# A change to a kernel

A Trainium2 kernel in Tile for eight cores. Each change is traced through the code before it is run; then its result is given, and at the end why.

## The inputs

From the reference program:

~~~python
D_MODEL = 1024
BATCH = 1
SEQ = 1024
DEPTH = 1
GM_WIDTH = D_MODEL
GM_GROUPS = 8
GM_GROUP_DIM = GM_WIDTH // GM_GROUPS
GM_CHUNK = 128
SSM_D_INNER = 2 * D_MODEL
SSM_HEAD_DIM = 64
SSM_HEADS = SSM_D_INNER // SSM_HEAD_DIM
SSM_GROUPS = 8
SSM_HEADS_PER_GROUP = SSM_HEADS // SSM_GROUPS
SSM_STATE = 128
SSM_CONV = 4
SSM_CHUNK = 128
SSM_CONV_DIM = SSM_D_INNER + 2 * SSM_GROUPS * SSM_STATE
N_BRANCH = 2
SPLITS = (
    GM_WIDTH,
    2 * GM_WIDTH,
    3 * GM_WIDTH,
    3 * GM_WIDTH + SSM_D_INNER,
    3 * GM_WIDTH + SSM_D_INNER + SSM_CONV_DIM,
    3 * GM_WIDTH + SSM_D_INNER + SSM_CONV_DIM + SSM_HEADS,
    3 * GM_WIDTH + SSM_D_INNER + SSM_CONV_DIM + SSM_HEADS + D_MODEL,
)
N_IN = 3 * GM_WIDTH + SSM_D_INNER + SSM_CONV_DIM + SSM_HEADS + N_BRANCH * D_MODEL
EPS = 1e-6
kernel_name = "hybrid_gmlp_ssd_gated_merge"
_drawn_inputs = setup_float32
def setup_float32(seed: int = 0) -> dict:
    key = jax.random.key(0)
    ks = jax.random.split(key, 24)
    nrm = jax.random.normal
    L, D = DEPTH, D_MODEL
    dt0 = jnp.exp(jax.random.uniform(ks[10], (L, SSM_HEADS), minval=np.log(1e-3), maxval=np.log(1e-1)))
    return {
        "x": nrm(ks[0], (BATCH, SEQ, D), jnp.float32),
        "c": nrm(ks[1], (BATCH, D), jnp.float32),
        "ada_w": nrm(ks[2], (L, D, 3 * D), jnp.float32) * D ** -0.5,
        "ada_b": 0.01 * nrm(ks[3], (L, 3 * D), jnp.float32),
        "norm_w": 1.0 + 0.1 * nrm(ks[4], (L, D), jnp.float32),
        "w_in": nrm(ks[5], (L, D, N_IN), jnp.float32) * D ** -0.5,
        "gm_ln_w": 1.0 + 0.1 * nrm(ks[6], (L, GM_WIDTH), jnp.float32),
        "gm_ln_b": 0.01 * nrm(ks[7], (L, GM_WIDTH), jnp.float32),
        "gm_ws": nrm(ks[8], (L, GM_GROUPS, GM_CHUNK, GM_CHUNK), jnp.float32) * GM_CHUNK ** -0.5,
        "gm_bs": 1.0 + 0.1 * nrm(ks[9], (L, GM_GROUPS, GM_CHUNK), jnp.float32),
        "conv_w": nrm(ks[11], (L, SSM_CONV, SSM_CONV_DIM), jnp.float32) * SSM_CONV ** -0.5,
        "conv_b": 0.01 * nrm(ks[12], (L, SSM_CONV_DIM), jnp.float32),
        "dt_bias": dt0 + jnp.log(-jnp.expm1(-dt0)),
        "a_log": jnp.log(jax.random.uniform(ks[13], (L, SSM_HEADS), minval=1.0, maxval=16.0)),
        "d_skip": 1.0 + 0.1 * nrm(ks[14], (L, SSM_HEADS), jnp.float32),
        "ssm_norm_w": 1.0 + 0.1 * nrm(ks[15], (L, SSM_D_INNER), jnp.float32),
        "w_proj_a": nrm(ks[16], (L, GM_WIDTH, D), jnp.float32) * GM_WIDTH ** -0.5,
        "w_proj_b": nrm(ks[17], (L, SSM_D_INNER, D), jnp.float32) * SSM_D_INNER ** -0.5,
        "w_out": nrm(ks[18], (L, D, D), jnp.float32) * D ** -0.5,
        "final_norm_w": 1.0 + 0.1 * nrm(ks[19], (D,), jnp.float32),
    }
def setup_float32(seed=0):
    import zlib
    import numpy as np
    out = dict(_drawn_inputs(seed))
    spreads = {}
    factors = {'ada_b': 5.493,
     'gm_ln_w': 3.422,
     'gm_ln_b': 39.527,
     'conv_b': 24.003,
     'd_skip': 20.294,
     'gm_bs': 2.72}
    for name, (base, spread) in spreads.items():
        noise = np.random.default_rng([zlib.crc32(name.encode()), seed]).standard_normal(out[name].shape)
        drawn = base * np.exp(spread * noise) if base else spread * noise
        out[name] = __import__('jax').numpy.asarray(drawn.astype(out[name].dtype))
    for name, factor in factors.items():
        out[name] = (out[name] * factor).astype(out[name].dtype)
    return out
def setup_inputs():
    return {k: jnp.asarray(v).astype(jnp.bfloat16) for k, v in setup_float32(0).items()}
~~~

## The kernel

This version passes the check below. Parts that the changes do not touch are left out, as marked.

~~~python
import concourse.bass as bass
import concourse.tile as tile
from concourse import mybir
from concourse.libnrt import PhysicalAddress, get_dma_mask_from_physical, logical_to_physical_core_id
from concourse.masks import make_identity
A = mybir.AluOpType
F = mybir.ActivationFunctionType
bf = mybir.dt.bfloat16
f32 = mybir.dt.float32
def chip_core(arm, r):
    phys = logical_to_physical_core_id(arm.logical - arm.logical % 8 + r, arm.node_id_4)
    return PhysicalAddress.from_phys(phys, node_id=arm.node_id_4)
GRP = [list(range(8))]
R8 = ("core_a", "core_b", "hbm")
EPS = 1e-6
def input_shard_spec():
    return {
        "x": (None, R8, None),
        "gm_ln_w": (None, R8),
        "gm_ln_b": (None, R8),
        "gm_ws": (None, R8, None, None),
        "gm_bs": (None, R8, None),
        "dt_bias": (None, R8),
        "a_log": (None, R8),
        "d_skip": (None, R8),
        "ssm_norm_w": (None, R8),
    }
def kernel(tc, ins, outs):
    nc = tc.nc
    V, S, T, P = nc.vector, nc.scalar, nc.tensor, nc.gpsimd
    nc_allow = nc.allow_low_precision("bf16 operands, fp32 accumulation") if hasattr(nc, "allow_low_precision") else None
    x = ins["x"][0]
    w_in = ins["w_in"][0]
    out = outs[0][0]
    SY = nc.sync
    ET = mybir.EngineType
    ENG = {ET.PE, ET.Activation, ET.DVE, ET.Pool, ET.SP}
    def after(late, early, why):
        tc.add_manual_dep(late.ins, early.ins.name, mybir.DependencyInfo(mybir.DependencyClass.Sync, mybir.DependencyReason.DATA), reason=why)
    with tc.sbuf_pool(name="sb", bufs=1) as sb, tc.sbuf_pool(name="wk", bufs=2) as wk, tc.psum_pool(name="mmp", bufs=4) as mmp, tc.manual_schedule(engines=ENG):
        cn = sb.tile([16, 128], bf, name="cn")
        dtb = sb.tile([128, 3, 4], bf, name="dtb")
        xown = sb.tile([128, 1024], bf, name="xown")
        SY.dma_start(out=cn[0:8, :], in_=ins["c"][0].rearrange("(k p) -> k p", p=128))
        S.dma_start(out=dtb[:, 1, :], in_=ins["a_log"][:].to_broadcast([128, 4]))
        S.dma_start(out=xown[:], in_=x)
        S.dma_start(out=cn[8:16, :], in_=ins["norm_w"][0].rearrange("(k p) -> k p", p=128))
        pid = SY.partition_id()
        w_v = w_in.rearrange("(k p) c -> p k c", p=128)
        ada_v = ins["ada_w"][0].rearrange("(k p) n -> p k n", p=128)
        ada = sb.tile([128, 8, 384], bf, name="ada", tag="ada")
        adab = sb.tile([1, 384], bf, name="adab")
        SY.dma_start(out=ada[:, :, 0:256], in_=ada_v[:, :, bass.ds(pid * 256, 256)])
        SY.dma_start(out=adab[:, 0:256], in_=ins["ada_b"][:, bass.ds(pid * 256, 256)])
        w_xbc = sb.tile([128, 8, 512], bf, name="w_xbc", tag="wx")
        def wload(tile_ap, base, mul):
            return SY.dma_start(out=tile_ap, in_=w_v[:, :, bass.ds(pid * mul + base, tile_ap.shape[-1])])
        wload(w_xbc[:, :, 384:512], 8192, 128)
        wload(w_xbc[:, :, 256:384], 7168, 128)
        w_tok = sb.tile([128, 8, 388], bf, name="w_tok")
        w_cm = sb.tile([128, 4, 8, 128], bf, name="w_cm")
        warm = sb.tile([128, 512], bf, name="warm")
        V.memset(warm[:], 0.0)
        ident = sb.tile([128, 128], bf, name="ident")
        make_identity(nc, ident[:])
        id8 = sb.tile([8, 8], f32, name="id8")
        make_identity(nc, id8[:])
        mhalf = sb.tile([128, 8], f32, name="mhalf")
        P.memset(mhalf[:], -0.5)
        xbc = sb.tile([128, 4, 3 + 1024], bf, name="xbc", tag="xbc")
        P.memset(xbc[:, :, 0:3], 0.0)
        ones = sb.tile([128, 128], bf, name="ones")
        P.memset(ones[:], 1.0)
        U = sb.tile([128, 128], bf, name="U")
        P.affine_select(out=U[:], in_=ones[:], pattern=[[1, 128]], compare_op=A.is_ge, fill=0.0, base=0, channel_multiplier=-1)
        L = sb.tile([128, 128], bf, name="L")
        P.affine_select(out=L[:], in_=ones[:], pattern=[[-1, 128]], compare_op=A.is_gt, fill=0.0, base=0, channel_multiplier=1)
        hT = sb.tile([128, 4, 8, 2, 128], bf, name="hT", tag="big2")
        hown = sb.tile([128, 4, 2, 128], bf, name="hown")
        def ht(k, lo, hi):
            return hT[:, k // 2, lo:hi, k % 2, :]
        cvo = sb.tile([128, 4, 1024], bf, name="cvo")
        szt = sb.tile([128, 8, 256], bf, name="szt")
        vg = sb.tile([128, 8, 128], bf, name="vg", tag="vg")
        gu = sb.tile([128, 1024], bf, name="gu", tag="gux")
        ug = sb.tile([128, 1024], bf, name="ug")
        SA = sb.tile([128, 8, 1, 128], bf, name="SA")
        S1 = sb.tile([128, 8, 2, 128], bf, name="S1")
        S2 = sb.tile([128, 8, 2, 128], bf, name="S2")
        def mm(shape=(128, 512), dt_=f32):
            return mmp.tile(list(shape), dt_, name="mm")
        def rsq_a(src, scale, bias, n):
            tmp = wk.tile([128, 8], f32, name="rsq")
            V.tensor_scalar(tmp[:, 0:n], src, scale, bias, A.mult, A.add)
            return tmp
        def rsq_b(dst, tmp, n):
            P.tensor_tensor(dst, tmp[:, 0:n], mhalf[:, 0:n], A.pow)
        def gather(dst, src, pat):
            with tc.collective(replica_groups=GRP, shared_outs=[dst], sems=1) as cc:
                inc = cc.remote_dma_broadcast_einops(dst, src, remote_sem=cc.sems[0], repeat=pat)
                cc.wait_inc(cc.sems[0], inc, acquire=[dst])
        def a2a(dst, src):
            with tc.collective(replica_groups=GRP, shared_outs=[dst], sems=1) as cc:
                inc = cc.remote_dma_broadcast_einops(dst.rearrange("p r a t -> p r (a t)"), src.rearrange("p r a t -> p r (a t)"), remote_sem=cc.sems[0], rearrange="R P S F -> S P R F")
                cc.wait_inc(cc.sems[0], inc, acquire=[dst])
        def warmup(n):
            ps = mm()
            for _ in range(n):
                T.matmul(ps[:], lhsT=warm[:, 0:128], rhs=warm[:], start=True, stop=True)
        mrow = sb.tile([1, 256], f32, name="mrow")
        mall = sb.tile([8, 256], f32, name="mall")
        ccm = tc.collective(replica_groups=GRP, shared_outs=[mall[:], hT[:]], sems=5)
        cc = ccm.__enter__()
        aneg = sb.tile([128, 4], f32, name="aneg")
        S.activation(aneg[:], dtb[:, 1, :], F.Exp)
        warmup(6)
        cnp = mm((128, 1024), bf)
        T.transpose(cnp[:, 0:16], cn[:], ident[0:16, 0:16])
        cs = sb.tile([128, 8], bf, name="cs")
        S.activation(cs[:], cnp[:, 0:8], F.Silu)
        ss = sb.tile([128, 1], f32, name="ss")
        rst = sb.tile([128, 1], f32, name="rst")
        junk = wk.tile([128, 1024], bf, name="junkd", bufs=1)
        V.scalar_tensor_tensor(junk[:], xown[:], 1.0, xown[:], A.mult, A.mult, accum_out=ss[:])
        rsq_b(rst[:], rsq_a(ss[:], 1.0 / 1024, EPS, 1), 1)
        normw = sb.tile([128, 8], f32, name="normw")
        V.tensor_copy(normw[:], cnp[:, 8:16])
        xn = wk.tile([128, 1024], bf, name="xsn")
        V.tensor_scalar(xn[:], xown[:], rst[:], None, A.mult)
        warmup(3)
        mps = mm()
        for k in range(8):
            T.matmul(mps[0:1, 0:256], lhsT=cs[:, k:k + 1], rhs=ada[:, k, 0:256], start=(k == 0), stop=(k == 7))
        mr = V.tensor_tensor(mrow[:], mps[0:1, 0:256], adab[:, 0:256], A.add)
        inc = cc.remote_dma_broadcast_einops(mall[:], mrow[:], remote_sem=cc.sems[0], repeat="R p f -> S (R p) f")
        cc.wait_inc(cc.sems[0], inc, acquire=[mall[:]])
        pac = tc.psum_pool(name="pa", bufs=1)
        pa = pac.__enter__()
        xps = [pa.tile([128, 4, 128], bf, name=f"xps{q}") for q in range(2)]
        for k in range(8):
            T.transpose(xps[k % 2][:, k // 2, :], xn[:, k * 128:(k + 1) * 128], ident[:])
        warmup(3)
        mtp = pa.tile([128, 16], f32, name="mtp")
        for j in range(2):
            T.transpose(mtp[:, j:16:2], mall[:, j * 128:(j + 1) * 128], id8[:])
        warmup(10)
        amul = sb.tile([128, 8], f32, name="amul")
        shf = sb.tile([128, 8], f32, name="shf")
        V.scalar_tensor_tensor(amul[:], mtp[:, 8:16], 1.0, normw[:], A.add, A.mult)
        V.tensor_copy(shf[:], mtp[:, 0:8])
        incs = []
        for k in range(8):
            o, i = hown[:, k // 2, k % 2, :], xps[k % 2][:, k // 2, :]
            if k % 2:
                he = V.tensor_scalar(o, i, amul[:, k:k + 1], shf[:, k:k + 1], A.mult, A.add)
                p = k // 2
                incs.append(cc.remote_dma_broadcast_einops(hT[:, p].rearrange("p r a t -> p r (a t)"), hown[:, p].rearrange("p a t -> p (a t)"), remote_sem=cc.sems[1 + p], repeat="R p f -> S p R f"))
            else:
                S.activation(o, i, F.Identity, scale=amul[:, k:k + 1], bias=shf[:, k:k + 1])
        cwb = sb.tile([128, 4, 5], bf, name="cwb")
        cw_v = ins["conv_w"][0].rearrange("t c -> c t")
        cb_v = ins["conv_b"][:].rearrange("o c -> c o")
        def cwload(i):
            base, mul = ((0, 256), (128, 256), (2048, 128), (3072, 128))[i]
            a = SY.dma_start(out=cwb[:, i, 0:4], in_=cw_v[bass.ds(pid * mul + base, 128), :])
            SY.dma_start(out=cwb[:, i, 4:5], in_=cb_v[bass.ds(pid * mul + base, 128), :])
            return a
        ld = wload(w_xbc[:, :, 0:256], 5120, 256)
        after(ld, mr, "modulation row goes out first")
        after(cwload(3), he, "the normalized rows go out first")
        for i in (2, 0, 1):
            cwload(i)
        wload(w_tok[:, :, 384:388], 9216, 4)
        wload(w_tok[:, :, 256:384], 1024, 128)
        wload(w_cm[:, 0], 0, 128)
        for i, n in ((0, "dt_bias"), (2, "d_skip")):
            SY.dma_start(out=dtb[:, i, :], in_=ins[n][:].to_broadcast([128, 4]))
        wload(w_cm[:, 1], 2048, 128)
        gws = sb.tile([128, 128], bf, name="gws")
        SY.dma_start(out=gws[:], in_=ins["gm_ws"][0, 0])
        gbs = sb.tile([2, 128], bf, name="gbs")
        P.memset(gbs[:], 0.0)
        SY.dma_start(out=gbs[0:1, :], in_=ins["gm_bs"][0])
        onb = sb.tile([2, 128], bf, name="onb")
        P.memset(onb[:], 1.0)
        SY.dma_start(out=onb[1:2, :], in_=ins["gm_ln_b"][:])
        sel = sb.tile([128, 2], bf, name="sel")
        P.memset(sel[:], 1.0)
        P.memset(sel[:, 0:1], 0.0)
        lnwb = sb.tile([128, 128], bf, name="lnwb")
        SY.dma_start(out=lnwb[:], in_=ins["gm_ln_w"][:].to_broadcast([128, 128]))
# ... lines 192 to 194 left out
        SY.dma_start(out=ada[:, :, 256:384], in_=ada_v[:, :, bass.ds(pid * 128 + 2048, 128)])
        SY.dma_start(out=adab[:, 256:384], in_=ins["ada_b"][:, bass.ds(pid * 128 + 2048, 128)])
        snw = sb.tile([128, 2], bf, name="snw")
        SY.dma_start(out=snw[:], in_=ins["ssm_norm_w"][0].rearrange("(i p) -> p i", p=128))
        wpa = sb.tile([128, 8, 1024], bf, name="wpa")
        wpb = sb.tile([128, 16, 1024], bf, name="wpb")
        fnw = sb.tile([128, 1024], bf, name="fnw")
        def proj_cm(w_ap, h, ps):
            for k in range(8):
                T.matmul(ps[:], lhsT=w_ap(k), rhs=ht(k, h * 4, h * 4 + 4), start=(k == 0), stop=(k == 7))
        def xbc_proj(i, h):
            ps = mm()
            proj_cm(lambda k: w_xbc[:, k, i * 128:(i + 1) * 128], h, ps)
            return ps
        def xbc_evac(i, h, ps):
            S.activation(xbc[:, i, 3 + h * 512:3 + (h + 1) * 512], ps[:], F.Identity)
        caccs = {}
        def conv(i, h, eng):
# ... lines 213 to 215 left out
            if eng is P:
                acc = wk.tile([128, 512], bf, name="caccp")
                P.tensor_scalar(acc[:], tap(0), cwf[:, i, 0:1], cwf[:, i, 4:5], A.mult, A.add)
                for t in range(1, 4):
                    tm = wk.tile([128, 512], bf, name="ctmpp")
                    P.tensor_scalar(tm[:], tap(t), cwf[:, i, t:t + 1], 0.0, A.mult, A.add)
                    a2 = wk.tile([128, 512], bf, name="caccp")[:] if t < 3 else out_
# ... lines 223 to 225 left out
            c = [c0s.pop((i, h))] + [wk.tile([128, 512], bf, name=f"cv{t}", bufs=1) for t in (1, 2, 3)]
# ... lines 227 to 233 left out
        def ctap(i, h):
            c0 = wk.tile([128, 512], bf, name="cv0", bufs=3)
            S.activation(c0[:], xbc[:, i, h * 512:h * 512 + 512], F.Identity, scale=cwf[:, i, 0:1], bias=cwf[:, i, 4:5])
            c0s[(i, h)] = c0
        def csilu(i, h):
            o = cvo[:, i, h * 512:(h + 1) * 512]
            S.activation(o, o, F.Silu)
        def v_proj(p):
            ps = mm((128, 2, 132))
            for q in range(2):
                c = p * 2 + q
                for k in range(8):
                    T.matmul(ps[:, q, :], lhsT=hT[:, k // 2, c, k % 2, :], rhs=w_tok[:, k, 256:388], start=(k == 0), stop=(k == 7))
            return ps
        def v_evac(p, ps):
            S.activation(vg[:, p * 2:p * 2 + 2, :], ps[:, :, 0:128], F.Identity)
            V.tensor_tensor(dt[:, p * 2:p * 2 + 2, :], ps[:, :, 128:132], dtb[:, 0, :].unsqueeze(1).to_broadcast([128, 2, 4]), A.add)
        dt = sb.tile([128, 8, 4], f32, name="dt")
        cwf = sb.tile([128, 4, 5], f32, name="cwf")
        def xbc_k(i, ps, ks):
            for k in ks:
                T.matmul(ps[:], lhsT=w_xbc[:, k, i * 128:(i + 1) * 128], rhs=ht(k, 0, 4), start=(k == 0), stop=(k == 7))
        def arrived(p):
            cc.wait_inc(cc.sems[1 + p], incs[p], acquire=[hT[:, p]])
        first = (3, 2, 0, 1)
        xp = {}
# ... lines 260 to 306 left out
        wo = sb.tile([128, 8, 1024], bf, name="wo", tag="big1")
        wlist = [(dst, ins[src][0].rearrange("(k p) c -> p k c", p=128), i) for dst, src, n in ((wpa, "w_proj_a", 4), (wpb, "w_proj_b", 8), (wo, "w_out", 4)) for i in range(n)]
        def wbig(lo, hi):
            first = None
            for dst, v, i in wlist[lo:hi]:
                d = SY.dma_start(out=dst[:, i * 2:(i + 1) * 2, :], in_=v[:, i * 2:(i + 1) * 2, :])
                first = first or d
            return first
        wbig(0, 7)
        snf = sb.tile([128, 2], f32, name="snf")
        P.tensor_scalar(snf[:], snw[:], 0.5, 0.0, A.mult, A.add)
        dskc = sb.tile([128, 2], f32, name="dskc")
        P.tensor_copy(dskc[0:64, :], dtb[0:64, 2, 0:4:2])
        P.tensor_copy(dskc[64:128, :], dtb[64:128, 2, 1:4:2])
        dgd = sb.tile([128, 2, 128], bf, name="dgd")
        for i in range(2):
            P.tensor_scalar(dgd[:, i, :], ident[:], dskc[:, i:i + 1], 0.0, A.mult, A.add)
        adt = sb.tile([128, 8, 4], f32, name="adt")
        ahi = sb.tile([128, 8, 4], bf, name="ahi")
        alo = sb.tile([128, 8, 4], bf, name="alo")
# ... lines 327 to 335 left out
        bst = sb.tile([128, 8, 6], f32, name="bst")
        for h in range(2):
            S.activation(gu[:, h * 512:(h + 1) * 512], pu[h][:], F.Gelu_apprx_tanh)
        ecum = sb.tile([128, 3, 8, 4], f32, name="ecum")
        dte = sb.tile([128, 8, 4], bf, name="dte")
# ... lines 341 to 343 left out
        st32 = sb.tile([128, 256], f32, name="st32")
        X = {}
        def f_gz(h):
            def go():
                psz = mm()
                proj_cm(lambda k: w_cm[:, 1, k, :], h, psz)
                thg = wk.tile([128, 512], bf, name="thg", tag="caccp")
                def ea():
                    S.activation(thg[:], psz[:], F.Tanh, scale=0.5)
                def ed():
                    sl = slice(h * 512, (h + 1) * 512)
                    gz = wk.tile([128, 512], bf, name="gz", tag="ctmpp")
                    V.scalar_tensor_tensor(gz[:], thg[:], 1.0, psz[:], A.add, A.mult)
                    V.tensor_tensor(ug[:, sl], gu[:, sl], gz[:], A.mult)
                return ea, ed
            return go
        def f_sz(p):
            def go():
                psz = mm((128, 2, 256))
                for q in range(2):
                    c = p * 2 + q
                    for k in range(8):
                        T.matmul(psz[:, q, :], lhsT=hT[:, k // 2, c, k % 2, :], rhs=w_tok[:, k, 0:256], start=(k == 0), stop=(k == 7))
                thz = wk.tile([128, 2, 256], bf, name="thg", tag="caccp")
                def ea():
                    S.activation(thz[:], psz[:], F.Tanh, scale=0.5)
                def ed():
                    V.scalar_tensor_tensor(szt[:, p * 2:p * 2 + 2, :], thz[:], 1.0, psz[:], A.add, A.mult)
                return ea, ed
            return go
        def f_gate(g, h):
            def go():
                ps = mm()
                proj_cm(lambda k: w_cm[:, 2 + g, k, :], h, ps)
                def ea():
                    S.activation(S1[:, h * 4:(h + 1) * 4, g, :], ps[:].rearrange("p (c t) -> p c t", t=128), F.Tanh, scale=0.5)
                return ea, None
            return go
        def pre(k):
            tk = slice(k * 128, (k + 1) * 128)
            tp = X["tb"]
            for i in (2, 0, 1):
                T.transpose(tp[:, i * 128:(i + 1) * 128], cvo[:, i, tk], ident[:])
            cbp = X["sm"][:, 256:384]
            T.matmul(cbp, lhsT=cvo[:, 2, tk], rhs=cvo[:, 3, tk], start=True, stop=True)
            X[k] = dict(tp=tp, cbp=cbp)
        def la(k):
            La = wk.tile([128, 4, 128], bf, name="La", bufs=4)
            P.tensor_tensor(La[:], L[:].unsqueeze(1).to_broadcast([128, 4, 128]), ahi[:, k, :].unsqueeze(2).to_broadcast([128, 4, 128]), A.mult)
            return La
        def dif(k, La):
            d = pb.tile([128, 4, 128], f32, name="dif", tag="dif")
            for r in range(4):
                T.matmul(d[:, r, :], lhsT=La[:, r, :], rhs=U[:], start=True, stop=True)
            X[k]["dif"] = d
        def send_pe(i2):
            tp2 = mm((128, 256), bf)
            for i in range(2):
                T.transpose(tp2[:, i * 128:(i + 1) * 128], X[i2]["yn"][:, i * 128:(i + 1) * 128], ident[:])
            X[i2]["tp2"] = tp2
        def send_ev(i2):
            for i in range(2):
                S.activation(S2[:, i2, i, :], X[i2]["tp2"][:, i * 128:(i + 1) * 128], F.Identity, scale=snf[:, i:i + 1])
        def norm(c):
            yn = wk.tile([128, 256], bf, name="yn", bufs=3)
            S.activation(yn[:], X[c]["yz"][:], F.Identity, scale=X[c]["ry"][:])
            X[c]["yn"] = yn
        def y_pe(j, bank="yp"):
            xj = X[j]
            tj = slice(j * 128, (j + 1) * 128)
            if j < 7:
                xj["csp"] = X["sm"][:, 0:256]
                T.matmul(xj["csp"], lhsT=xj["btk"][:], rhs=xj["xdd"][:].rearrange("p r q -> p (r q)"), start=True, stop=True)
            yp = pb.tile([128, 512], f32, name="yp", tag=bank)
            for i in range(2):
                T.matmul(yp[:, i * 128:(i + 1) * 128], lhsT=cvo[:, i, tj], rhs=dgd[:, i, :], start=(i == 0), stop=False, skip_group_check=True)
            for r in range(4):
                T.matmul(yp[:, r * 64:(r + 1) * 64], lhsT=xj["M"][:, r, :], rhs=xj["xd"][:, r, :], start=False, stop=(j == 0 and r == 3), skip_group_check=True)
            if j > 0:
                T.matmul(yp[:, 256:512], lhsT=cvo[:, 3, tj], rhs=X[j - 1]["stb"][:], start=False, stop=True, skip_group_check=True)
            xj["yp"] = yp
        def y_dve(j):
            yp = X[j]["yp"]
            yz = wk.tile([128, 256], bf, name="yz", bufs=3)
            X[j]["yz"] = yz
            if j == 0:
                return (lambda: None, lambda: None, lambda: V.tensor_tensor(yz[:], yp[:, 0:256], szt[:, j, :], A.mult))
            t1 = wk.tile([128, 256], f32, name="t1", bufs=1)
            t2 = wk.tile([128, 256], bf, name="t2", bufs=1)
            return (lambda: V.tensor_tensor(r4(t1[:]), r4(yp[:, 256:512]), ecum[:, 0, j, :].unsqueeze(2).to_broadcast([128, 4, 64]), A.mult),
                    lambda: V.tensor_tensor(t2[:], t1[:], yp[:, 0:256], A.add),
                    lambda: V.tensor_tensor(yz[:], t2[:], szt[:, j, :], A.mult))
        def y_sq(j):
            junk2 = wk.tile([128, 256], bf, name="junk2", bufs=1)
            sy = wk.tile([128, 1], f32, name="sy")
            S.activation(junk2[:], X[j]["yz"][:], F.Square, scale=0.5, accum_out=sy[:])
            X[j]["sy"] = sy
        def y_rs(j):
            tq = rsq_a(X[j]["sy"][:], 1.0 / 256, EPS, 1)
            ry = wk.tile([128, 1], f32, name="ry", bufs=3)
            rsq_b(ry[:], tq, 1)
            X[j]["ry"] = ry
        def decay(j):
            if 0 < j < 7:
                P.tensor_tensor(r4(st32[:]), r4(st32[:]), ecum[:, 2, j, :].unsqueeze(2).to_broadcast([128, 4, 64]), A.mult)
        def slot(k, filler, fev, extra_pe=None, extra_dve=None):
            j = k - 1
            La = X["La", k]
            X["sm"] = pb.tile([128, 384], f32, name="sm")
            X["tb"] = pb.tile([128, 384], bf, name="tb")
# ... lines 454 to 463 left out
            E = wk.tile([128, 4, 128], bf, name="E")
            S.activation(E[:], X[k]["dif"][:], F.Exp)
            fa()
            xd = wk.tile([128, 4, 64], bf, name="xd")
            V.tensor_tensor(xd[:], r4(X[k]["tp"][:, 0:256]), dt[:, k, :].unsqueeze(2).to_broadcast([128, 4, 64]), A.mult)
            X[k]["xd"] = xd
            btk = wk.tile([128, 128], bf, name="btk")
            V.tensor_copy(btk[:], X[k]["tp"][:, 256:384])
            X[k]["btk"] = btk
            if 0 <= j < 7:
# ... lines 474 to 477 left out
                stb = wk.tile([128, 256], bf, name="stb")
                S.copy(stb[:], st32[:])
                X[j]["stb"] = stb
            xdd = wk.tile([128, 4, 64], bf, name="xdd")
# ... lines 482 to 488 left out
            cbm = wk.tile([128, 128], bf, name="cbm")
            M = wk.tile([128, 4, 128], bf, name="M")
# ... lines 491 to 509 left out
        grow = sb.tile([1, 128], bf, name="grow")
        gall = sb.tile([1, 8, 128], bf, name="gall")
        def gate_pe():
            X["gps"] = mm()
            for k in range(8):
                T.matmul(X["gps"][0:1, 0:128], lhsT=cs[:, k:k + 1], rhs=ada[:, k, 256:384], start=(k == 0), stop=(k == 7))
# ... lines 516 to 520 left out
        cum = pb.tile([128, 3, 32], f32, name="sm")
        for q, m in enumerate((U, L, ones)):
            T.matmul(cum[:, q, :], lhsT=m[:], rhs=ahi[:].rearrange("p a b -> p (a b)"), start=True, stop=False)
            T.matmul(cum[:, q, :], lhsT=m[:], rhs=alo[:].rearrange("p a b -> p (a b)"), start=False, stop=True)
        S.activation(ecum[:].rearrange("p q a b -> p q (a b)"), cum[:], F.Exp)
        for c in range(8):
            bl = V.bn_stats(bst[:, c, :], vg[:, c, :])
        after(wbig(7, 16), bl, "the statistics go out first")
        SY.dma_start(out=fnw[:], in_=ins["final_norm_w"][:].unsqueeze(0).to_broadcast([128, 1024]))
        bsa = sb.tile([128, 8, 48], f32, name="bsa")
        V.tensor_tensor(grow[:], X["gps"][0:1, 0:128], adab[:, 256:384], A.add)
        with tc.collective(replica_groups=GRP, shared_outs=[bsa[:], gall[:]], sems=2) as cc:
            inc = cc.remote_dma_broadcast_einops(bsa[:], bst[:].rearrange("p a b -> p (a b)"), remote_sem=cc.sems[0], repeat="R p f -> S p R f")
            inc2 = cc.remote_dma_broadcast_einops(gall[:], grow[:], remote_sem=cc.sems[1], repeat="R p f -> S p R f")
            cc.wait_inc(cc.sems[0], inc, acquire=[bsa[:]])
            cc.wait_inc(cc.sems[1], inc2, acquire=[gall[:]])
        V.tensor_copy(dte[:], ecum[:, 1])
        e2 = f_sz(0)()
        e1[0]()
        e1[1]()
        WT = sb.tile([128, 128], bf, name="WT")
        gbh = sb.tile([2, 128], bf, name="gbh")
        mv = sb.tile([128, 8, 2], f32, name="mv")
        rv = sb.tile([128, 8], f32, name="rv")
        nmr = sb.tile([128, 8], f32, name="nmr")
        vn = sb.tile([128, 8, 128], bf, name="vn")
        spp = {}
        def tpw():
            X["tpw"] = mm((128, 1024), bf)
            T.transpose(X["tpw"][:, 0:128], gws[:], ident[:])
        def ln_a():
            for c in range(8):
                V.bn_aggr(mv[:, c, :], bsa[:, :, c * 6:(c + 1) * 6])
            X["tv"] = rsq_a(mv[:, :, 1], 1.0, EPS, 8)
        def ln_r():
            rsq_b(rv[:], X["tv"], 8)
        def ln_w():
            V.scalar_tensor_tensor(WT[:], X["tpw"][:, 0:128], 0.5, U[:], A.mult, A.mult)
        def ln_n():
            V.scalar_tensor_tensor(nmr[:], mv[:, :, 0], -1.0, rv[:], A.mult, A.mult)
        def ln_b(cd, ca):
            for c in cd:
                V.tensor_scalar(vn[:, c, :], vg[:, c, :], mv[:, c, 0:1], rv[:, c:c + 1], A.subtract, A.mult)
            for c in ca:
                S.activation(vn[:, c, :], vg[:, c, :], F.Identity, scale=rv[:, c:c + 1], bias=nmr[:, c:c + 1])
        def wsum():
            X["ws"] = mm((2, 128))
            T.matmul(X["ws"][:], lhsT=sel[:], rhs=WT[:], start=True, stop=True)
        def ln_g():
            V.scalar_tensor_tensor(gbh[:], gbs[:], 0.5, X["ws"][:], A.mult, A.add)
        def ln_c(h):
            hs = slice(h * 4, h * 4 + 4)
            V.tensor_tensor(vn[:, hs, :], vn[:, hs, :], lnwb[:].unsqueeze(1).to_broadcast([128, 4, 128]), A.mult)
        def spatial_pe(h):
            ps = mm()
            T.matmul(ps[:], lhsT=onb[:], rhs=gbh[:].unsqueeze(1).to_broadcast([2, 4, 128]), start=True, stop=False, skip_group_check=True)
            for q in range(4):
                T.matmul(ps[:, q * 128:(q + 1) * 128], lhsT=vn[:, h * 4 + q, :], rhs=WT[:], start=False, stop=(q == 3), skip_group_check=True)
            spp[h] = ps
        def spatial_ev(h):
            V.tensor_tensor(SA[:, h * 4:(h + 1) * 4, 0, :], spp[h][:].rearrange("p (c t) -> p c t", t=128), ug[:, h * 512:(h + 1) * 512].rearrange("p (c t) -> p c t", t=128), A.mult)
        gateb = sb.tile([128, 1024], bf, name="gateb")
        RA = sb.tile([128, 8, 1, 128], bf, name="RA")
        R1 = sb.tile([128, 8, 2, 128], bf, name="R1", tag="ada")
        R2 = sb.tile([128, 8, 2, 128], bf, name="R2", tag="xbc")
        mg = sb.tile([128, 8, 128], bf, name="mg", tag="vg")
        def gate_bc(n):
            ps = mm()
            T.matmul(ps[:], lhsT=ones[0:1, :], rhs=gall[:, n * 4:(n + 1) * 4, :], start=True, stop=True)
            X["gb", n] = ps
        def gate_ev(n):
            S.activation(gateb[:, n * 512:(n + 1) * 512], X["gb", n][:], F.Identity, scale=0.5)
        def projA(half, js=range(4), pA=None):
            pA = pA or mm((128, 4, 128))
            for jj in js:
                j = half * 4 + jj
                for q in range(8):
                    T.matmul(pA[:, jj, :], lhsT=wpa[:, q, j * 128:(j + 1) * 128], rhs=RA[:, q, 0, :], start=(q == 0), stop=(q == 7))
            return pA
        mas = {}
        def projA_ev(half, pA):
            ma = wk.tile([128, 4, 128], f32, name="ma", tag="xsn")
            V.scalar_tensor_tensor(ma[:], R1[:, half * 4:half * 4 + 4, 0, :], 1.0, pA[:], A.add, A.mult)
            mas[half] = ma
        def seq(*fs):
            def go():
                for f in fs:
                    f()
            return go
        def fl(f, *a):
            return lambda: f(*a)
        ev = slot(0, f_gz(1), e2, extra_pe=tpw, extra_dve=ln_a)
        ev = slot(1, f_sz(1), ev, extra_dve=seq(ln_w, ln_r))
        ev = slot(2, f_gate(0, 0), ev, extra_pe=wsum, extra_dve=seq(ln_n, fl(ln_b, (0,), (1,))))
        ev = slot(3, f_sz(2), ev, extra_dve=seq(ln_g, fl(ln_b, (2, 3, 4), (5,)), fl(ln_c, 0)))
        ev = slot(4, f_gate(0, 1), ev, extra_pe=fl(spatial_pe, 0), extra_dve=seq(fl(ln_b, (6,), (7,)), fl(ln_c, 1), fl(spatial_ev, 0)))
        ev = slot(5, f_sz(3), ev, extra_pe=fl(spatial_pe, 1), extra_dve=fl(spatial_ev, 1))
        ev = slot(6, f_gate(1, 0), ev, extra_pe=fl(gate_bc, 0), extra_dve=seq(fl(a2a, RA[:], SA[:]), fl(gate_ev, 0)))
        X["sm"] = pb.tile([128, 384], f32, name="sm")
        X["tb"] = pb.tile([128, 384], bf, name="tb")
        pre(7)
        dif(7, X["La", 7])
        y_pe(6)
        gate_bc(1)
        send_pe(4)
        E = wk.tile([128, 4, 128], bf, name="E")
        S.activation(E[:], X[7]["dif"][:], F.Exp)
        xd = wk.tile([128, 4, 64], bf, name="xd")
        V.tensor_tensor(xd[:], r4(X[7]["tp"][:, 0:256]), dt[:, 7, :].unsqueeze(2).to_broadcast([128, 4, 64]), A.mult)
        X[7]["xd"] = xd
        V.tensor_tensor(st32[:], st32[:], X[6]["csp"], A.add)
        stb = wk.tile([128, 256], bf, name="stb")
        S.copy(stb[:], st32[:])
        X[6]["stb"] = stb
        cbm = wk.tile([128, 128], bf, name="cbm")
        V.tensor_tensor(cbm[:], X[7]["cbp"], U[:], A.mult)
        M = wk.tile([128, 4, 128], bf, name="M")
        X[7]["M"] = M
        V.tensor_tensor(M[:], E[:], cbm[:].unsqueeze(1).to_broadcast([128, 4, 128]), A.mult)
        for f in y_dve(6):
            f()
        norm(5)
        y_pe(7, "dif")
        evl = f_gate(1, 1)()
        send_pe(5)
        pA = {}
        pA[0] = projA(0, (0, 1))
        send_ev(4)
        ev[0]()
        y_sq(6)
        y_rs(6)
        for f in y_dve(7):
            f()
        gate_ev(1)
        y_sq(7)
        y_rs(7)
        send_ev(5)
        norm(6)
        send_pe(6)
        norm(7)
        send_pe(7)
        send_ev(6)
        for i in range(2):
            V.tensor_scalar(S2[:, 7, i, :], X[7]["tp2"][:, i * 128:(i + 1) * 128], snf[:, i:i + 1], None, A.mult)
        a2a(R2[:], S2[:])
        evl[0]()
        rt = sb.tile([128, 1], f32, name="rt")
        S.activation(rt[:], mhalf[:, 0:1], F.Sqrt, scale=-1.0)
        projA(0, (2, 3), pA[0])
        pA[1] = projA(1)
        for k in range(8):
            V.tensor_tensor(wo[:, k, :], wo[:, k, :], gateb[:], A.mult)
        a2a(R1[:], S1[:])
        projA_ev(0, pA[0])
        projA_ev(1, pA[1])
        pb_.__exit__(None, None, None)
        poc = tc.psum_pool(name="po", bufs=1)
        po = poc.__enter__()
        xf = sb.tile([128, 1024], bf, name="xf", tag="gux")
        so = sb.tile([128, 5], f32, name="so")
        for qt in range(4):
            pB = mm((128, 2, 128))
            for jj in range(2):
                j = qt * 2 + jj
                for q in range(16):
                    T.matmul(pB[:, jj, :], lhsT=wpb[:, q, j * 128:(j + 1) * 128], rhs=R2[:, q // 2, q % 2, :], start=(q == 0), stop=(q == 15))
            mb = wk.tile([128, 2, 128], f32, name="mb", tag="cv0", bufs=3)
            V.scalar_tensor_tensor(mb[:], R1[:, qt * 2:qt * 2 + 2, 1, :], 1.0, pB[:], A.add, A.mult)
            V.tensor_tensor(mg[:, qt * 2:qt * 2 + 2, :], mas[qt // 2][:, qt % 2 * 2:qt % 2 * 2 + 2, :], mb[:], A.add)
        fall = sb.tile([128, 8, 1024], bf, name="fall", tag="big2")
        ccm = tc.collective(replica_groups=GRP, shared_outs=[fall[:]], sems=6)
        cc = ccm.__enter__()
        cuts = (0, 256, 512, 768, 896, 1024)
        pos = [po.tile([128, 256], f32, name=f"pos{n}") for n in range(4)] + [mm((128, 128))]
        def wout(n, ks):
            for k in ks:
                T.matmul(pos[n][:, 0:cuts[n + 1] - cuts[n]], lhsT=mg[:, k, :], rhs=wo[:, k, cuts[n]:cuts[n + 1]], start=False, stop=(k == 7), skip_group_check=True)
        def wres(n):
            T.matmul(pos[n][:, 0:cuts[n + 1] - cuts[n]], lhsT=ident[:], rhs=xown[:, cuts[n]:cuts[n + 1]], start=True, stop=False, skip_group_check=True)
        s3 = sb.tile([128, 1], f32, name="s3")
        def wsq(n):
            w = cuts[n + 1] - cuts[n]
            junk3 = wk.tile([128, 256], bf, name="junk3", tag="junk2", bufs=1)
            S.activation(junk3[:, 0:w], pos[n][:, 0:w], F.Square, accum_out=so[:, n:n + 1])
        def wxf(n):
            V.tensor_tensor(xf[:, cuts[n]:cuts[n + 1]], pos[n][:, 0:cuts[n + 1] - cuts[n]], fnw[:, cuts[n]:cuts[n + 1]], A.mult)
# ... lines 707 to 717 left out
        V.tensor_reduce(out=s3[:], in_=so[:, 0:4], axis=mybir.AxisListType.X, op=A.add)
        V.tensor_scalar(s3[:], s3[:], 1024 * EPS, 1.0 / 1024, A.add, A.mult)
        S.activation(rt[:], so[:, 4:5], F.Sqrt, scale=1.0 / 1024, bias=s3[:])
        wxf(4)
        ro = sb.tile([128, 1], f32, name="ro")
        V.reciprocal(ro[:], rt[:])
        fin = [sb.tile([128, 512], bf, name=f"fin{h}") for h in range(2)]
        for h in range(2):
            V.tensor_scalar(fin[h][:], xf[:, h * 512:(h + 1) * 512], ro[:], None, A.mult)
        parts = ((1,), (2, 3), (4, 5, 6, 7))
        for arm in tc.SwitchCoreId([ET.Pool, ET.SP]):
            rank = arm.logical % 8
            root = chip_core(arm, 0)
            if rank:
                g = [rank in p for p in parts].index(True)
                for h in range(2):
                    cc.remote_dma(fall[:, rank, h * 512:(h + 1) * 512], fin[h][:], remote_sem=cc.sems[h * 3 + g], pid=root.pnc, routing_id=root.rid, dma_engine_mask=get_dma_mask_from_physical(arm.pa.phys, root.phys))
            else:
                for h in range(2):
                    SY.dma_start(out=out[0:128, h * 512:(h + 1) * 512], in_=fin[h][:])
                cc.wait_entry_barrier(synchronizes=[fall[:]])
                for h in range(2):
                    for g, p in enumerate(parts):
                        n = sum(get_dma_mask_from_physical(chip_core(arm, r).phys, root.phys).bit_count() for r in p)
                        blk = fall[:, p[0]:p[-1] + 1, h * 512:(h + 1) * 512]
                        cc.wait_inc(cc.sems[h * 3 + g], n, acquire=[blk])
                        SY.dma_start(out=out[p[0] * 128:(p[-1] + 1) * 128, h * 512:(h + 1) * 512].rearrange("(r p) f -> p r f", p=128), in_=blk)
        ccm.__exit__(None, None, None)
        poc.__exit__(None, None, None)
~~~

## The check

Each version is built for the chip and then run in the instruction-level simulator with its race detector on. The run must end, and the outputs must be finite and agree with the reference within bounds. A version can fail by a data race, a semaphore race, a deadlock, NaN or inf, wrong values, a read of memory that it has not written, or a refusal by the build. The simulator fills memory that was never written with NaN and refuses most reads of bytes that still belong to an earlier tile. Tile gives a tile its slot at its first write; tiles of one tag take their slots in the order in which the code first writes them, while other ready work may be reordered; a deadlock over slots is found when the kernel is built.

## Change 1, to the kernel above

~~~diff
--- before.py
+++ after.py
@@ -37,15 +37,16 @@
     ENG = {ET.PE, ET.Activation, ET.DVE, ET.Pool, ET.SP}
     def after(late, early, why):
         tc.add_manual_dep(late.ins, early.ins.name, mybir.DependencyInfo(mybir.DependencyClass.Sync, mybir.DependencyReason.DATA), reason=why)
-    with tc.sbuf_pool(name="sb", bufs=1) as sb, tc.sbuf_pool(name="wk", bufs=2) as wk, tc.psum_pool(name="mmp", bufs=4) as mmp, tc.manual_schedule(engines=ENG):
-        cn = sb.tile([16, 128], bf, name="cn")
+    with tc.sbuf_pool(name="sb", bufs=1) as sb, tc.sbuf_pool(name="wk", bufs=2) as wk, tc.tile_pool(name="dr", bufs=1, space=bass.MemoryType.DRAM) as dr, tc.psum_pool(name="mmp", bufs=4) as mmp, tc.manual_schedule(engines=ENG):
+        cn = sb.tile([8, 128], bf, name="cn")
+        nw = sb.tile([8, 128], bf, name="nw")
         dtb = sb.tile([128, 3, 4], bf, name="dtb")
         xown = sb.tile([128, 1024], bf, name="xown")
-        SY.dma_start(out=cn[0:8, :], in_=ins["c"][0].rearrange("(k p) -> k p", p=128))
+        pid = SY.partition_id()
+        S.dma_start(out=xown[:], in_=x)
+        S.dma_start(out=cn[:], in_=ins["c"][0].rearrange("(k p) -> k p", p=128))
+        S.dma_start(out=nw[:], in_=ins["norm_w"][0].rearrange("(k p) -> k p", p=128))
         S.dma_start(out=dtb[:, 1, :], in_=ins["a_log"][:].to_broadcast([128, 4]))
-        S.dma_start(out=xown[:], in_=x)
-        S.dma_start(out=cn[8:16, :], in_=ins["norm_w"][0].rearrange("(k p) -> k p", p=128))
-        pid = SY.partition_id()
         w_v = w_in.rearrange("(k p) c -> p k c", p=128)
         ada_v = ins["ada_w"][0].rearrange("(k p) n -> p k n", p=128)
         ada = sb.tile([128, 8, 384], bf, name="ada", tag="ada")
@@ -111,20 +112,18 @@
         mall = sb.tile([8, 256], f32, name="mall")
         ccm = tc.collective(replica_groups=GRP, shared_outs=[mall[:], hT[:]], sems=5)
         cc = ccm.__enter__()
+        warmup(6)
+        cnp = mm((128, 1024), bf)
+        T.transpose(cnp[:, 0:8], cn[:], ident[0:8, 0:8])
+        cs = sb.tile([128, 8], bf, name="cs")
+        S.activation(cs[:], cnp[:, 0:8], F.Silu)
         aneg = sb.tile([128, 4], f32, name="aneg")
         S.activation(aneg[:], dtb[:, 1, :], F.Exp)
-        warmup(6)
-        cnp = mm((128, 1024), bf)
-        T.transpose(cnp[:, 0:16], cn[:], ident[0:16, 0:16])
-        cs = sb.tile([128, 8], bf, name="cs")
-        S.activation(cs[:], cnp[:, 0:8], F.Silu)
         ss = sb.tile([128, 1], f32, name="ss")
         rst = sb.tile([128, 1], f32, name="rst")
         junk = wk.tile([128, 1024], bf, name="junkd", bufs=1)
         V.scalar_tensor_tensor(junk[:], xown[:], 1.0, xown[:], A.mult, A.mult, accum_out=ss[:])
         rsq_b(rst[:], rsq_a(ss[:], 1.0 / 1024, EPS, 1), 1)
-        normw = sb.tile([128, 8], f32, name="normw")
-        V.tensor_copy(normw[:], cnp[:, 8:16])
         xn = wk.tile([128, 1024], bf, name="xsn")
         V.tensor_scalar(xn[:], xown[:], rst[:], None, A.mult)
         warmup(3)
@@ -136,6 +135,10 @@
         cc.wait_inc(cc.sems[0], inc, acquire=[mall[:]])
         pac = tc.psum_pool(name="pa", bufs=1)
         pa = pac.__enter__()
+        nwp = pa.tile([128, 1024], bf, name="nwp")
+        T.transpose(nwp[:, 0:8], nw[:], ident[0:8, 0:8])
+        normw = sb.tile([128, 8], f32, name="normw")
+        V.tensor_copy(normw[:], nwp[:, 0:8])
         xps = [pa.tile([128, 4, 128], bf, name=f"xps{q}") for q in range(2)]
         for k in range(8):
             T.transpose(xps[k % 2][:, k // 2, :], xn[:, k * 128:(k + 1) * 128], ident[:])
@@ -157,6 +160,8 @@
                 incs.append(cc.remote_dma_broadcast_einops(hT[:, p].rearrange("p r a t -> p r (a t)"), hown[:, p].rearrange("p a t -> p (a t)"), remote_sem=cc.sems[1 + p], repeat="R p f -> S p R f"))
             else:
                 S.activation(o, i, F.Identity, scale=amul[:, k:k + 1], bias=shf[:, k:k + 1])
+        pre_silu = sb.tile([128, 1], f32, name="pre_silu")
+        S.activation(pre_silu[:], mhalf[:, 0:1], F.Silu)
         cwb = sb.tile([128, 4, 5], bf, name="cwb")
         cw_v = ins["conv_w"][0].rearrange("t c -> c t")
         cb_v = ins["conv_b"][:].rearrange("o c -> c o")
@@ -165,11 +170,13 @@
             a = SY.dma_start(out=cwb[:, i, 0:4], in_=cw_v[bass.ds(pid * mul + base, 128), :])
             SY.dma_start(out=cwb[:, i, 4:5], in_=cb_v[bass.ds(pid * mul + base, 128), :])
             return a
-        ld = wload(w_xbc[:, :, 0:256], 5120, 256)
-        after(ld, mr, "modulation row goes out first")
+        xs_v = w_v[:, :, bass.ds(pid * 256 + 5120, 256)]
+        after(SY.dma_start(out=w_xbc[:, 0:4, 0:256], in_=xs_v[:, 0:4]), mr, "modulation row goes out first")
         after(cwload(3), he, "the normalized rows go out first")
-        for i in (2, 0, 1):
-            cwload(i)
+        cwload(2)
+        SY.dma_start(out=w_xbc[:, 4:8, 0:256], in_=xs_v[:, 4:8])
+        cwload(0)
+        cwload(1)
         wload(w_tok[:, :, 384:388], 9216, 4)
         wload(w_tok[:, :, 256:384], 1024, 128)
         wload(w_cm[:, 0], 0, 128)
@@ -429,7 +436,7 @@
             if j == 0:
                 return (lambda: None, lambda: None, lambda: V.tensor_tensor(yz[:], yp[:, 0:256], szt[:, j, :], A.mult))
             t1 = wk.tile([128, 256], f32, name="t1", bufs=1)
-            t2 = wk.tile([128, 256], bf, name="t2", bufs=1)
+            t2 = wk.tile([128, 256], bf, name="t2", bufs=2)
             return (lambda: V.tensor_tensor(r4(t1[:]), r4(yp[:, 256:512]), ecum[:, 0, j, :].unsqueeze(2).to_broadcast([128, 4, 64]), A.mult),
                     lambda: V.tensor_tensor(t2[:], t1[:], yp[:, 0:256], A.add),
                     lambda: V.tensor_tensor(yz[:], t2[:], szt[:, j, :], A.mult))
@@ -529,11 +536,16 @@
         SY.dma_start(out=fnw[:], in_=ins["final_norm_w"][:].unsqueeze(0).to_broadcast([128, 1024]))
         bsa = sb.tile([128, 8, 48], f32, name="bsa")
         V.tensor_tensor(grow[:], X["gps"][0:1, 0:128], adab[:, 256:384], A.add)
+        V.tensor_scalar(grow[:], grow[:], 0.5, None, A.mult)
         with tc.collective(replica_groups=GRP, shared_outs=[bsa[:], gall[:]], sems=2) as cc:
             inc = cc.remote_dma_broadcast_einops(bsa[:], bst[:].rearrange("p a b -> p (a b)"), remote_sem=cc.sems[0], repeat="R p f -> S p R f")
             inc2 = cc.remote_dma_broadcast_einops(gall[:], grow[:], remote_sem=cc.sems[1], repeat="R p f -> S p R f")
             cc.wait_inc(cc.sems[0], inc, acquire=[bsa[:]])
             cc.wait_inc(cc.sems[1], inc2, acquire=[gall[:]])
+        gateb = sb.tile([128, 1024], bf, name="gateb")
+        gdr = dr.tile([1, 1024], bf, name="gdr")
+        SY.dma_start(out=gdr[:], in_=gall[:].rearrange("o r f -> o (r f)"))
+        SY.dma_start(out=gateb[:], in_=gdr[:].to_broadcast([128, 1024]))
         V.tensor_copy(dte[:], ecum[:, 1])
         e2 = f_sz(0)()
         e1[0]()
@@ -579,17 +591,10 @@
             spp[h] = ps
         def spatial_ev(h):
             V.tensor_tensor(SA[:, h * 4:(h + 1) * 4, 0, :], spp[h][:].rearrange("p (c t) -> p c t", t=128), ug[:, h * 512:(h + 1) * 512].rearrange("p (c t) -> p c t", t=128), A.mult)
-        gateb = sb.tile([128, 1024], bf, name="gateb")
         RA = sb.tile([128, 8, 1, 128], bf, name="RA")
         R1 = sb.tile([128, 8, 2, 128], bf, name="R1", tag="ada")
         R2 = sb.tile([128, 8, 2, 128], bf, name="R2", tag="xbc")
         mg = sb.tile([128, 8, 128], bf, name="mg", tag="vg")
-        def gate_bc(n):
-            ps = mm()
-            T.matmul(ps[:], lhsT=ones[0:1, :], rhs=gall[:, n * 4:(n + 1) * 4, :], start=True, stop=True)
-            X["gb", n] = ps
-        def gate_ev(n):
-            S.activation(gateb[:, n * 512:(n + 1) * 512], X["gb", n][:], F.Identity, scale=0.5)
         def projA(half, js=range(4), pA=None):
             pA = pA or mm((128, 4, 128))
             for jj in js:
@@ -615,13 +620,13 @@
         ev = slot(3, f_sz(2), ev, extra_dve=seq(ln_g, fl(ln_b, (2, 3, 4), (5,)), fl(ln_c, 0)))
         ev = slot(4, f_gate(0, 1), ev, extra_pe=fl(spatial_pe, 0), extra_dve=seq(fl(ln_b, (6,), (7,)), fl(ln_c, 1), fl(spatial_ev, 0)))
         ev = slot(5, f_sz(3), ev, extra_pe=fl(spatial_pe, 1), extra_dve=fl(spatial_ev, 1))
-        ev = slot(6, f_gate(1, 0), ev, extra_pe=fl(gate_bc, 0), extra_dve=seq(fl(a2a, RA[:], SA[:]), fl(gate_ev, 0)))
+        szed = ev[1]
+        ev = slot(6, f_gate(1, 0), (ev[0], None), extra_dve=fl(a2a, RA[:], SA[:]))
         X["sm"] = pb.tile([128, 384], f32, name="sm")
         X["tb"] = pb.tile([128, 384], bf, name="tb")
         pre(7)
         dif(7, X["La", 7])
         y_pe(6)
-        gate_bc(1)
         send_pe(4)
         E = wk.tile([128, 4, 128], bf, name="E")
         S.activation(E[:], X[7]["dif"][:], F.Exp)
@@ -637,36 +642,51 @@
         M = wk.tile([128, 4, 128], bf, name="M")
         X[7]["M"] = M
         V.tensor_tensor(M[:], E[:], cbm[:].unsqueeze(1).to_broadcast([128, 4, 128]), A.mult)
-        for f in y_dve(6):
-            f()
+        y6 = y_dve(6)
+        y6[0]()
+        y6[1]()
         norm(5)
         y_pe(7, "dif")
         evl = f_gate(1, 1)()
         send_pe(5)
         pA = {}
-        pA[0] = projA(0, (0, 1))
+        pA[0] = projA(0, (0, 1, 2))
+        szed()
+        y7 = y_dve(7)
+        y7[0]()
+        y7[1]()
+        y6[2]()
+        y7[2]()
+        cc2 = tc.collective(replica_groups=GRP, shared_outs=[R2[:]], sems=1)
+        cx2 = cc2.__enter__()
+        sy2 = sb.tile([128, 2], f32, name="sy2")
+        ry2 = sb.tile([128, 2], f32, name="ry2")
         send_ev(4)
         ev[0]()
-        y_sq(6)
-        y_rs(6)
-        for f in y_dve(7):
-            f()
-        gate_ev(1)
-        y_sq(7)
-        y_rs(7)
+        for j in (6, 7):
+            junk2 = wk.tile([128, 256], bf, name="junk2", bufs=1)
+            S.activation(junk2[:], X[j]["yz"][:], F.Square, scale=0.5, accum_out=sy2[:, j - 6:j - 5])
+        rsq_b(ry2[:], rsq_a(sy2[:], 1.0 / 256, EPS, 2), 2)
         send_ev(5)
-        norm(6)
+        for j, eng in ((6, S), (7, V)):
+            yn = wk.tile([128, 256], bf, name="yn", bufs=3)
+            if j == 6:
+                S.activation(yn[:], X[j]["yz"][:], F.Identity, scale=ry2[:, 0:1])
+            else:
+                V.tensor_scalar(yn[:], X[j]["yz"][:], ry2[:, 1:2], None, A.mult)
+            X[j]["yn"] = yn
+        send_pe(7)
         send_pe(6)
-        norm(7)
-        send_pe(7)
         send_ev(6)
         for i in range(2):
             V.tensor_scalar(S2[:, 7, i, :], X[7]["tp2"][:, i * 128:(i + 1) * 128], snf[:, i:i + 1], None, A.mult)
-        a2a(R2[:], S2[:])
+        inc = cx2.remote_dma_broadcast_einops(R2[:].rearrange("p r a t -> p r (a t)"), S2[:].rearrange("p r a t -> p r (a t)"), remote_sem=cx2.sems[0], rearrange="R P S F -> S P R F")
+        cx2.wait_inc(cx2.sems[0], inc, acquire=[R2[:]])
+        cc2.__exit__(None, None, None)
         evl[0]()
         rt = sb.tile([128, 1], f32, name="rt")
         S.activation(rt[:], mhalf[:, 0:1], F.Sqrt, scale=-1.0)
-        projA(0, (2, 3), pA[0])
+        projA(0, (3,), pA[0])
         pA[1] = projA(1)
         for k in range(8):
             V.tensor_tensor(wo[:, k, :], wo[:, k, :], gateb[:], A.mult)
@@ -688,7 +708,7 @@
             V.scalar_tensor_tensor(mb[:], R1[:, qt * 2:qt * 2 + 2, 1, :], 1.0, pB[:], A.add, A.mult)
             V.tensor_tensor(mg[:, qt * 2:qt * 2 + 2, :], mas[qt // 2][:, qt % 2 * 2:qt % 2 * 2 + 2, :], mb[:], A.add)
         fall = sb.tile([128, 8, 1024], bf, name="fall", tag="big2")
-        ccm = tc.collective(replica_groups=GRP, shared_outs=[fall[:]], sems=6)
+        ccm = tc.collective(replica_groups=GRP, shared_outs=[fall[:]], sems=8)
         cc = ccm.__enter__()
         cuts = (0, 256, 512, 768, 896, 1024)
         pos = [po.tile([128, 256], f32, name=f"pos{n}") for n in range(4)] + [mm((128, 128))]
@@ -724,23 +744,23 @@
         fin = [sb.tile([128, 512], bf, name=f"fin{h}") for h in range(2)]
         for h in range(2):
             V.tensor_scalar(fin[h][:], xf[:, h * 512:(h + 1) * 512], ro[:], None, A.mult)
-        parts = ((1,), (2, 3), (4, 5, 6, 7))
-        for arm in tc.SwitchCoreId([ET.Pool, ET.SP]):
+        parts = ((1,), (2, 3), (4, 5), (6, 7))
+        for arm in tc.SwitchCoreId([ET.Pool, ET.SP, ET.Activation]):
             rank = arm.logical % 8
             root = chip_core(arm, 0)
             if rank:
                 g = [rank in p for p in parts].index(True)
                 for h in range(2):
-                    cc.remote_dma(fall[:, rank, h * 512:(h + 1) * 512], fin[h][:], remote_sem=cc.sems[h * 3 + g], pid=root.pnc, routing_id=root.rid, dma_engine_mask=get_dma_mask_from_physical(arm.pa.phys, root.phys))
+                    cc.remote_dma(fall[:, rank, h * 512:(h + 1) * 512], fin[h][:], remote_sem=cc.sems[h * 4 + g], pid=root.pnc, routing_id=root.rid, dma_engine_mask=get_dma_mask_from_physical(arm.pa.phys, root.phys))
             else:
-                for h in range(2):
-                    SY.dma_start(out=out[0:128, h * 512:(h + 1) * 512], in_=fin[h][:])
+                for h, eng in ((0, SY), (1, S)):
+                    eng.dma_start(out=out[0:128, h * 512:(h + 1) * 512], in_=fin[h][:])
                 cc.wait_entry_barrier(synchronizes=[fall[:]])
-                for h in range(2):
+                for h, eng in ((0, SY), (1, S)):
                     for g, p in enumerate(parts):
                         n = sum(get_dma_mask_from_physical(chip_core(arm, r).phys, root.phys).bit_count() for r in p)
                         blk = fall[:, p[0]:p[-1] + 1, h * 512:(h + 1) * 512]
-                        cc.wait_inc(cc.sems[h * 3 + g], n, acquire=[blk])
-                        SY.dma_start(out=out[p[0] * 128:(p[-1] + 1) * 128, h * 512:(h + 1) * 512].rearrange("(r p) f -> p r f", p=128), in_=blk)
+                        cc.wait_inc(cc.sems[h * 4 + g], n, acquire=[blk])
+                        eng.dma_start(out=out[p[0] * 128:(p[-1] + 1) * 128, h * 512:(h + 1) * 512].rearrange("(r p) f -> p r f", p=128), in_=blk)
         ccm.__exit__(None, None, None)
         poc.__exit__(None, None, None)
~~~

### Trace

1. The diff, in order.
 - Pool line: new DRAM pool `dr`. `cn` shrinks to [8,128] and a new `nw` [8,128] takes `norm_w`. The `c` load moves to `S`, and `pid` is read earlier.
 - Start: `warmup(6)` and the `cn` transpose come before `aneg`. `normw` now comes from a new PSUM tile `nwp` in pool `pa`.
 - `pre_silu`, a 4-byte tile, is added.
 - The `w_xbc[:, :, 0:256]` load is split by k into 0:4 and 4:8.
 - `t2` gets two slots.
 - Gate: `grow` is halved on V. `gateb` is filled by SBUF to DRAM `gdr` to SBUF, and `gate_bc`/`gate_ev` go.
 - Slot 6: `szed = ev[1]` is postponed.
 - Tail: new order of `y6`/`y7`, `sy2`/`ry2`, `send_pe(7)` before `send_pe(6)`, the R2 exchange opened by hand, and `projA` cut as (0,1,2) and (3,).
 - End: 8 semaphores, four groups, half the output on ACT.

2. Start. `cn[:]` is [8,128] against `ident[0:8, 0:8]`, giving [128,8] bf16 in `cnp[:, 0:8]`. Silu reads exactly those 8 columns. The old reader of `cnp[:, 8:16]` is removed. `nw` is fully loaded with 8 rows, and `nwp[:, 0:8]` is written before `V.tensor_copy(normw[:], nwp[:, 0:8])`. An even count of bf16 elements from column 0 keeps the two-byte transpose pairs aligned, as the Trainium skill's PSUM page requires. On V, the `normw` copy precedes `amul`, its only printed reader.

3. Does `nwp` fit in PSUM? `mmp` holds 4 banks. `pa` prints `nwp` (1024 × 2 = 2048 bytes, one bank), `xps0`, `xps1`, `mtp`: 4 banks. The sum is 8 of 8. Later `pb` prints tags `sm`, `tb`, `dif`, `yp`, also 4, which leaves no room for `pa`, so `pa` must be closed before `pb` is filled. Lines 260 to 306 hold that close and are left out; no printed line takes a ninth bank.

4. Weight split. `xs_v` is [128,8,256] at column 5120 + 256·pid. Trips: k 0..3 in the first DMA, 4..7 in the second. Together they cover all of `w_xbc[:, :, 0:256]`. Is the second half ungated? It needs no gate for correctness, since the `after` edge only delays traffic, and matmuls that read k = 4 depend on its DMA through Tile's tracking. `pid` is still an SP value used on SP queues.

5. `pre_silu` reads `mhalf`, memset on Pool, and nobody reads the result. The SBUF growth is about 256 bytes for `nw`, 512 for the second `t2` slot and small columns.

6. Gate. `grow` = sum, then `grow` × 0.5, both on V; the remote send of `grow` comes after both writes. In bf16 a halving is exact, so `gateb` equals the former 0.5 · gate. `gall` [1,8,128] flattens to [1,1024], fully received by `cc.wait_inc(cc.sems[1], inc2, acquire=[gall[:]])`. Could the second DMA read `gdr` before it lands? Both sit on SP, and the Trainium skill's DMA page says queue order does not order them; `gdr` is a Tile tile, written then read, so the dependency becomes a completion wait. The reader `wo[:, k, :]` × `gateb` follows likewise. SP has only these DMAs until the end, and `wbig(7, 16)` is queued earlier, so `wo` is not held behind `gall`.

7. Postponed `szed`. After slot 5, `ev` is `f_sz(3)`'s pair, so `szed` writes `szt[:, 6:8, :]`. Slot 6 gets `(ev[0], None)`; `f_gate` already returns `(ea, None)` into slot 3, so None is an accepted second member. Readers: slot 6 has j = 5, which uses `szt[:, 5]` from `f_sz(2)`; `y6[2]` and `y7[2]` read 6 and 7 after `szed()`. `thz` in tag `caccp` lives longer, but no later printed tile takes that tag.

8. V order at the tail: M(7), y6[0], y6[1], szed, y7[0], y7[1], y6[2], y7[2]. `t1` has one slot: y7[0] rewrites it after y6[1] has read it. `t2` of 6 is still live when y7[1] writes `t2` of 7; with `bufs=2` they are two slots. With one slot V would have blocked on itself, so the change in `t2` closes this. `yz` has 3 slots: 5, 6, 7.

9. Can the four `mm` slots close a cycle? At the tail's start `SZ3` (until szed) and `G10` (until `ev[0]`) are live; slot 6's transpose is presumed drained, though its lines are partly hidden. PE order: tp2_4, y_pe(7), G11, tp2_5, pA0, tp2_7, tp2_6, pA1.
 - tp2_4 and G11 fill four. tp2_5 needs szed (V, needing only y_pe(6) and earlier work) or `send_ev(4)` (ACT, after norm(5)). pA0 takes the other slot.
 - Live: G10, G11, tp2_5, pA0. tp2_7 takes G10's slot after `ev[0]`, or tp2_5's after `send_ev(5)`; neither needs tp2_7. tp2_6 takes the remaining one.
 - pA1 uses what `send_ev(6)` or V's S2[7] frees.

10. Would a strict rotation change that? Then tp2_6, fourth after G11, would want G11's slot, which `evl[0]()` frees on ACT only after `send_ev(6)`, a reader of tp2_6: a cycle. Slots come from a free pool, so tp2_6 is not bound to G11's place. The old code also wrote tp2_5 with G10, gb1, tp2_4 and G11 live, relying on a later-coded release on another engine.

11. `sy2`: j − 6 = 0, 1 fills columns 0:1 and 1:2. `rsq_a(..., 2)` reads both; Pool writes `ry2` 0:2 in SBUF, legal there. `yn6` uses column 0 and `yn7` column 1. `yn` has 3 slots: 5, 6, 7, with 4 released by `send_pe(4)`. `S2[:, 6]` comes from `send_ev(6)` and `S2[:, 7]` from V, before the send.

12. R2 exchange: entered early, same pattern string as `a2a`, one semaphore, one wait, exit before `a2a(R1...)`. No collective opens in between. R2 reuses tag `xbc`, whose readers are the convolutions before slot 0. The RA exchange precedes it on every core, so `projA(0, (0, 1, 2))` cannot depend on R2.

13. `projA` jj 0,1,2 then 3: each column block has its own q = 0 start and q = 7 stop. A later start clears bits of the bank, but blocks run one after another, so no partial sum is open.

14. Output. h·4+g spans 0..7 with `sems=8`. Group (4,5) gives g = 2, (6,7) gives g = 3; sender and receiver use the same index, and n sums the masks of that group's ranks. `blk` slices 1:2, 2:4, 4:6, 6:8 cover 1..7. ACT is named in `SwitchCoreId`, and each `eng.dma_start` in the loop over `parts` reads a `blk` acquired by its wait. The two engines write disjoint columns of `out`.

15. Weighing: no printed access is unordered or unwritten. The riskiest new accesses are the `gdr` round trip, closed by Tile tracking `gdr`, and the swapped `send_pe` order under held `mm` slots, closed by free-pool allocation plus `send_ev(5)` preceding `send_ev(6)`. Residual doubt lies in the hidden bank use near `pa` and the allocator. The forecast is a pass.

Verdict before the run: it passes the check (chance of passing: 75 in 100).

### Result

The version passed the check.

## Why change 1 passed

A near version deadlocked:

~~~text
concourse.bass_interp.DeadlockException: Deadlock detected!
Tile t2_1296 (needed by I-1298, InstTensorTensor from kernel.py::441) is waiting for a slot of tag 't2' (without tag= or offset=, a tile's tag is its name) of pool 'wk' (bufs=1); all of that tag's slots are held by t2_1243.
If the tiles on a line above must be live at the same time, raise bufs= for their tag or give some of them another tag.
Core 0, ins I-1299, InstTensorTensor from kernel.py::442 deadlocked waiting for instruction I-1298, InstTensorTensor from kernel.py::441 to start in instruction I-1299
[cut]
~~~

From that version to this one:

~~~diff
--- before.py
+++ after.py
@@ -38,5 +38,5 @@
     def after(late, early, why):
         tc.add_manual_dep(late.ins, early.ins.name, mybir.DependencyInfo(mybir.DependencyClass.Sync, mybir.DependencyReason.DATA), reason=why)
-    with tc.sbuf_pool(name="sb", bufs=1) as sb, tc.sbuf_pool(name="wk", bufs=2) as wk, tc.psum_pool(name="mmp", bufs=4) as mmp, tc.manual_schedule(engines=ENG):
+    with tc.sbuf_pool(name="sb", bufs=1) as sb, tc.sbuf_pool(name="wk", bufs=2) as wk, tc.tile_pool(name="dr", bufs=1, space=bass.MemoryType.DRAM) as dr, tc.psum_pool(name="mmp", bufs=4) as mmp, tc.manual_schedule(engines=ENG):
         cn = sb.tile([8, 128], bf, name="cn")
         nw = sb.tile([8, 128], bf, name="nw")
@@ -437,5 +437,5 @@
                 return (lambda: None, lambda: None, lambda: V.tensor_tensor(yz[:], yp[:, 0:256], szt[:, j, :], A.mult))
             t1 = wk.tile([128, 256], f32, name="t1", bufs=1)
-            t2 = wk.tile([128, 256], bf, name="t2", bufs=1)
+            t2 = wk.tile([128, 256], bf, name="t2", bufs=2)
             return (lambda: V.tensor_tensor(r4(t1[:]), r4(yp[:, 256:512]), ecum[:, 0, j, :].unsqueeze(2).to_broadcast([128, 4, 64]), A.mult),
                     lambda: V.tensor_tensor(t2[:], t1[:], yp[:, 0:256], A.add),
@@ -544,5 +544,7 @@
             cc.wait_inc(cc.sems[1], inc2, acquire=[gall[:]])
         gateb = sb.tile([128, 1024], bf, name="gateb")
-        SY.dma_start(out=gateb[:], in_=gall[0:1].rearrange("o r f -> o (r f)").to_broadcast([128, 1024]))
+        gdr = dr.tile([1, 1024], bf, name="gdr")
+        SY.dma_start(out=gdr[:], in_=gall[:].rearrange("o r f -> o (r f)"))
+        SY.dma_start(out=gateb[:], in_=gdr[:].to_broadcast([128, 1024]))
         V.tensor_copy(dte[:], ecum[:, 1])
         e2 = f_sz(0)()
~~~

The likeliest place to break was the tail on VectorE. In the new order `y7[1]()` writes the second `t2` before `y6[2]()`, the reader of the first, has run. Issue order there is `y6[1]`, `szed()`, `y7[0]`, `y7[1]`, `y6[2]`, `y7[2]`. With one slot, the second `t2` could start only after a read that sits behind it on the same in-order queue.

The line that keeps it right is `t2 = wk.tile([128, 256], bf, name="t2", bufs=2)`.

The near version had `bufs=1`. Its message says the slots of tag `t2` "are held by t2_1243" while t2_1296 waits, and that I-1299 waits for I-1298 to start: a `yz` product stuck behind the `t2` add. The rule comes from the message and the stated slot rule: tiles live together need that many slots of their tag. `t1` can keep one slot, because `y6[1]` reads it before `y7[0]` rewrites it.

The near version also fed `gateb` by one DMA with a broadcast SBUF source; the message does not mention it, and no run of that form alone is shown. In the passing version `gdr` stands between two tracked DMAs, and `gall` is held for its readers by `acquire=[gall[:]]`: `cc.wait_inc` itself executes nothing, but this core's later reads of that buffer wait for the count.

On a chip. No chip run of this version is shown, and a pass in the simulator leaves that open.

The trace in hindsight. The forecast was right. Step 8 decided it: it ordered the VectorE calls and named `bufs=2` as the line that closes the cycle, as the message confirms. Step 7 holds in "no later printed tile takes that tag": the tile named `thg` in `f_gz` and `f_sz`, and `caccp` in `conv`, all share `caccp`, but no printed line first writes one of them after the tile of `f_sz(3)`. Steps 3 and 9 rested partly on left-out lines (the close of `pa`, slot 6), and step 10 on free-pool allocation; the pass settles those doubts for this build. Step 15 ranked `gdr` and the `send_pe` order as riskiest and left out `t2`, the place the near version shows to be fatal.

To carry over. When a change interleaves two calls' closures on one in-order engine, count, for each temporary tag, how many tiles are written before the first one's last reader is issued, and compare it with `bufs`.
